# A change to a kernel

A Trainium2 kernel in raw Bass. Each change is traced through the code before it is run; then its result is given, and at the end why.

## The inputs

From the reference program:

~~~python
D_MODEL = 1024
BATCH = 1
SEQ = 512
DEPTH = 1
GRID_W = 64
MEM_LEN = 256
EPS = 1e-6
NEG_INF = -1e30
NA_HEADS = 8
NA_WIDTH = D_MODEL // 2
NA_HEAD_DIM = NA_WIDTH // NA_HEADS
NA_WIN_ROWS = 8
NA_WIN_COLS = 16
NA_QBLOCK_COLS = 16
NA_KBLOCK_COLS = NA_QBLOCK_COLS + NA_WIN_COLS
POOL_SIZES = (2, 4, 8, 16)
POOL_WIDTH = D_MODEL // 2
POOL_GROUP = POOL_WIDTH // len(POOL_SIZES)
XA_HEADS = 4
XA_WIDTH = D_MODEL // 2
XA_HEAD_DIM = XA_WIDTH // XA_HEADS
N_BRANCH = 3
IN_COLS = 3 * NA_WIDTH + POOL_WIDTH + XA_WIDTH + N_BRANCH * D_MODEL
PEER_HEADS = 8
PEER_KEYS = 128
PEER_EXPERTS = PEER_KEYS * PEER_KEYS
PEER_QDIM = 256
PEER_TOPK = 16
PEER_CHUNK = 64
kernel_name = 'hybrid_na_pool_memxattn_peer_encoder'
_drawn_inputs = setup_inputs
def setup_inputs(seed: int = 0) -> dict:
    key = jax.random.key(seed)
    ks = jax.random.split(key, 24)
    f32 = jnp.float32
    L = DEPTH
    def nrm(k, shape, scale):
        return jax.random.normal(k, shape, f32) * scale
    def gain(k, shape):
        return 1.0 + 0.05 * jax.random.normal(k, shape, f32)
    return {
        'x': nrm(ks[0], (BATCH, SEQ, D_MODEL), 1.0),
        'mem': nrm(ks[1], (BATCH, MEM_LEN, D_MODEL), 1.0),
        'mix_norm_g': gain(ks[2], (L, D_MODEL)),
        'mem_norm_g': gain(ks[3], (L, D_MODEL)),
        'w_in': nrm(ks[4], (L, D_MODEL, IN_COLS), D_MODEL ** -0.5),
        'gate_b': nrm(ks[5], (L, N_BRANCH * D_MODEL), 0.1),
        'w_mem_kv': nrm(ks[6], (L, D_MODEL, 2 * XA_WIDTH), D_MODEL ** -0.5),
        'na_q_g': gain(ks[7], (L, NA_HEAD_DIM)),
        'na_k_g': gain(ks[8], (L, NA_HEAD_DIM)),
        'na_rpb': nrm(ks[9], (L, NA_HEADS, 2 * NA_WIN_ROWS - 1, 2 * NA_WIN_COLS - 1), 0.5),
        'pool_w': nrm(ks[10], (L, len(POOL_SIZES), POOL_GROUP, POOL_GROUP), POOL_GROUP ** -0.5),
        'pool_scale': gain(ks[11], (L, POOL_WIDTH)),
        'xa_q_g': gain(ks[12], (L, XA_HEAD_DIM)),
        'xa_k_g': gain(ks[13], (L, XA_HEAD_DIM)),
        'w_branch_na': nrm(ks[14], (L, NA_WIDTH, D_MODEL), NA_WIDTH ** -0.5),
        'w_branch_pool': nrm(ks[15], (L, POOL_WIDTH, D_MODEL), POOL_WIDTH ** -0.5),
        'w_branch_xa': nrm(ks[16], (L, XA_WIDTH, D_MODEL), XA_WIDTH ** -0.5),
        'w_out': nrm(ks[17], (L, D_MODEL, D_MODEL), D_MODEL ** -0.5),
        'ffn_norm_g': gain(ks[18], (L, D_MODEL)),
        'peer_w_q': nrm(ks[19], (L, D_MODEL, PEER_HEADS * PEER_QDIM), D_MODEL ** -0.5),
        'peer_sub_keys': nrm(ks[20], (L, PEER_HEADS, 2, PEER_KEYS, PEER_QDIM // 2), (PEER_QDIM // 2) ** -0.5),
        'peer_u': nrm(ks[21], (L, PEER_EXPERTS, D_MODEL), D_MODEL ** -0.5),
        'peer_v': nrm(ks[22], (L, PEER_EXPERTS, D_MODEL), 0.5),
    }
def setup_inputs(seed=0):
    import zlib
    import numpy as np
    out = dict(_drawn_inputs(seed))
    spreads = {}
    factors = {'mem_norm_g': 3.691,
     'na_q_g': 3.702,
     'na_k_g': 3.868,
     'xa_q_g': 5.034,
     'xa_k_g': 4.423,
     'pool_scale': 3.396}
    for name, (base, spread) in spreads.items():
        noise = np.random.default_rng([zlib.crc32(name.encode()), seed]).standard_normal(out[name].shape)
        drawn = base * np.exp(spread * noise) if base else spread * noise
        out[name] = jnp.asarray(drawn.astype(out[name].dtype))
    for name, factor in factors.items():
        out[name] = (out[name] * factor).astype(out[name].dtype)
    return out
~~~

## The kernel

This version passes the check below. Parts that the changes do not touch are left out, as marked.

~~~python
import numpy as np
import concourse.bass as bass
from concourse import mybir
from concourse.alu_op_type import AluOpType as ALU
F32 = mybir.dt.float32
F32R = mybir.dt.float32r
U32 = mybir.dt.uint32
ACT = mybir.ActivationFunctionType
AX_X = mybir.AxisListType.X
P = 128
D = 1024
KD = D // P
T = 512
TT = T // P
M = 256
MT = M // P
W = 512
KW = W // P
NORM_EPS = 1e-6
MASKED = -1e30
GRID_R, GRID_C = 8, 64
# ... lines 22 to 36 left out
HALF = 512
# ... lines 38 to 44 left out
    for sem, value in waits:
# ... lines 46 to 49 left out
def bank4(bank):
    return bank[:].rearrange("p (a b) -> p a b", a=4)
N_KV, N_MIX, N_GATE, N_OUT, N_WQ = 2, 5, KD, 2, 4
FIRST_GATE = N_KV + N_MIX
FIRST_OUT = FIRST_GATE + N_GATE
FIRST_WQ = FIRST_OUT + N_OUT
LOADS = FIRST_WQ + N_WQ
PARTS = 4
NT = MT + TT
LAG = PARTS - 1
def is_gate(load):
    return FIRST_GATE <= load < FIRST_OUT
def count_pieces():
    pieces, done, ready, first = [], [], {}, []
    n = 0
    for load in range(LOADS):
        first.append(len(pieces))
        banks = MT if load < N_KV else 3 if is_gate(load) else TT
        for k in range(KD):
            pieces.append((load, k))
            if k == KD - 1:
                for i in range(banks):
# ... lines 72 to 76 left out
        if is_gate(load):
            for b in range(3):
                pieces.append((load, KD + b))
# ... lines 80 to 83 left out
PIECES, PIECE_DONE, BANK_READY, FIRST_PIECE = count_pieces()
def piece_source(mem_, p):
    load, k = PIECES[p]
    if is_gate(load):
        if k >= KD:
            return mem_["wbr_raw"][:, load % 2, (k - KD) * W:(k - KD + 1) * W]
        return mem_["wring"][:, load % 2, k * 3 * P:(k + 1) * 3 * P]
    return mem_["wring"][:, load % 2, k * W:(k + 1) * W]
def piece_loaded(eng, sem, p):
    load, k = PIECES[p]
    if k == 0:
        eng.wait_ge(sem["w_loaded"][load % 2], 16 * (load // 2 + 1))
    if k == KD:
        eng.wait_ge(sem["wbr_loaded"][load % 2], 16 * ((load - FIRST_GATE) // 2 + 1))
def round_piece(act, mem_, sem, p):
    piece_loaded(act, sem, p)
    if p >= PARTS:
        act.wait_ge(sem["pe_steps"], PIECE_DONE[p - PARTS])
    src = piece_source(mem_, p)
    act.activation(mem_["wr_part"][:, p % PARTS, 0:src.shape[1]], src, ACT.Copy).then_inc(sem["w_rounded"], 1)
def rest_of_piece(pool, mem_, sem, p):
    pool.wait_ge(sem["w_rounded"], p + 1)
    if p >= PARTS:
        pool.wait_ge(sem["pe_steps"], PIECE_DONE[p - PARTS])
    src = piece_source(mem_, p)
    n = src.shape[1]
    pool.tensor_tensor(mem_["wl_part"][:, p % PARTS, 0:n], src, mem_["wr_part"][:, p % PARTS, 0:n].bitcast(F32),
                       ALU.subtract).then_inc(sem["w_split"], 1)
def load_weights(sp, sem, mem_, io, n):
    if n >= 2:
        last = FIRST_PIECE[n - 1] - (3 if is_gate(n - 2) else 0)
# ... lines 115 to 120 stand in the diff
    return pe.matmul(out, a[1], b[0], start=False, stop=stop)
def piece_products(pe, mem_, sem, p, banks, lhs, rhs, free=None):
    load, k = PIECES[p]
    pe.wait_ge(sem["w_split"], p + 1)
    for i, bank in enumerate(banks):
        if free and k == 0:
            pe.wait_ge(sem["prod_copied"], free(i))
        last = three_passes(pe, bank, [lhs(i, n) for n in (0, 1)], [rhs(i, n) for n in (0, 1)],
                            k == 0, k == KD - 1)
        if k == KD - 1 or i == len(banks) - 1:
            last.then_inc(sem["pe_steps"], 1)
HALVES = [(0, 0), (1, 0), (0, 1), (1, 1)] + [(i, half) for i in range(MT, NT) for half in range(2)]
TILE_AT = [(0, 3), (0, 6), (1, 1), (1, 4)]
def split_turned(dve, mem_, sem, name, bank, gain, dst_r, dst_l, n):
    tmp = mem_["turned"][:, n % 2, :].rearrange("p (a b) -> p a b", a=4)
    dve.wait_ge(sem[name + "_turned"], n + 1)
    dve.tensor_tensor(tmp, bank4(bank), gain.unsqueeze(2).to_broadcast([P, 4, P]),
                      ALU.mult).then_inc(sem[name + "_gained"], 1)
    dve.wait_ge(sem[name + "_gained"], n + 1)
    dve.tensor_copy(dst_r, tmp).then_inc(sem[name + "_rounded"], 1)
    dve.wait_ge(sem[name + "_rounded"], n + 1)
    dve.tensor_tensor(dst_l, tmp, dst_r.bitcast(F32), ALU.subtract).then_inc(sem[name + "_split"], 1)
TURNS = 2 + 3 * TT
TURN_AT = [(4, 1), (4, 2), (4, 3), (4, 4), (4, 5), (4, 6), (5, 1), (5, 3), (5, 5), (5, 7),
# ... lines 145 to 154 stand in the diff
    ppad, pooled = mem_["ppad"], mem_["yT"][:, 1]
    xn = (mem_["xnr"], mem_["xnl"])
# ... lines 157 to 162 stand in the diff
        u -= XA_PAIRS
        h0 = 4 * (u % 4 // 2) + u % 2
        return True, u // 4, (h0, h0 + 2)
    def copied_before(load):
        return MT * min(load, N_KV) + TT * max(load - N_KV, 0)
    STAGES = [(MT * XA_H, XA_D), (TT * NA_H, NA_D), (TT * NA_H, NA_D), (TT * XA_H, XA_D)]
    GROUP0 = [0, 8, 40, 72]
    GAIN0 = [2 * NA_D + XA_D, 0, NA_D, 2 * NA_D]
    ROOT_AT = 4
    with nc.Block() as block:
        @block.sync
        def _(sp):
            for i in range(MT):
                sp.dma_start(x[:, i, :], io["mem"][i * P:(i + 1) * P, :]).then_inc(sem["x_loaded"][i], 16)
            sp.dma_start(mem_["consts"][:], io["consts"]).then_inc(sem["consts_loaded"], 16)
            load_weights(sp, sem, mem_, io, 0)
            for i in range(TT):
                sp.dma_start(x[:, MT + i, :], io["x"][i * P:(i + 1) * P, :]).then_inc(sem["x_loaded"][MT + i], 16)
            load_weights(sp, sem, mem_, io, 1)
            sp.dma_start(mem_["gains"][:], io["gains"]).then_inc(sem["gains_loaded"], 16)
            for n in range(2, FIRST_GATE):
                load_weights(sp, sem, mem_, io, n)
            for v in range(3):
# ... lines 186 to 197 stand in the diff
            def turn_halves(n0, count):
                for n in range(n0, n0 + count):
                    i, half = HALVES[n]
                    pe.wait_ge(sem["x_normed"], i + 1)
                    if n >= 2:
                        pe.wait_ge(sem["x_gained"], n - 1)
                    for q in range(4):
                        k = 4 * half + q
                        last = pe.transpose(bank4(turn_bank[n % 2])[:, q, :], x[:, i, k * P:(k + 1) * P], ident)
                    last.then_inc(sem["x_turned"], 1)
            def turn_heads(n):
                stage = 0 if n < 2 else 1 + (n - 2) // TT
                pe.wait_ge(sem["normed"], stage + 1)
                if n >= 2:
                    pe.wait_ge(sem["turn_copied"], n - 1)
                for q in range(4):
                    if n < 2:
                        src = kvmem[:, 0, q % 2, (2 * n + q // 2) * P:(2 * n + q // 2 + 1) * P]
                    else:
                        f = (n - 2) % TT
                        src = nraw[:, stage - 1, q, f * P:(f + 1) * P]
                    last = pe.transpose(bank4(turn_bank[n % 2])[:, q, :], src, ident)
# ... lines 220 to 222 left out
            for p in range(LAST):
                load, k = PIECES[p]
                rows = [w[:, p % PARTS, :] for w in wparts]
                free = (lambda i: copied_before(load - 1) + min(i, MT - 1 if load <= N_KV else TT) + 1) if load else None
# ... lines 227 to 230 left out
                if load < N_KV:
                    piece_products(pe, mem_, sem, p, [b[:] for b in prod_bank[0:MT]],
                                   lambda i, n: memn[n][:, k, i * P:(i + 1) * P], lambda i, n: rows[n], free)
                elif load < N_KV + 4:
                    piece_products(pe, mem_, sem, p, [b[:] for b in prod_bank],
                                   lambda i, n: xn[n][:, k, i * P:(i + 1) * P], lambda i, n: rows[n], free)
                else:
                    piece_products(pe, mem_, sem, p, [b[:] for b in prod_bank],
                                   lambda i, n: rows[n][:, i * P:(i + 1) * P], lambda i, n: xn[n][:, k, :], free)
# ... lines 240 to 244 left out
            def scores(u):
                if u == 0:
                    pe.wait_ge(sem["turn_copied"], TURNS)
                if u >= 2:
                    pe.wait_ge(sem["logits"], u - 1)
                na, i, heads = pair_of(u)
                for e, h in enumerate(heads):
                    if na:
                        rows = slice(64 * (h % 2), 64 * (h % 2) + 64)
                        lhsT = qkxT[rows, 0, h // 2, i * P:(i + 1) * P]
                        rhs = qkxT[rows, 1, h // 2, KEY0[i]:KEY0[i] + M]
                    else:
                        lhsT, rhs = qkxT[:, 2, h, i * P:(i + 1) * P], kmT[:, h, :]
                    last = pe.matmul(score_bank[u % 2][:, e * M:(e + 1) * M], lhsT, rhs, start=True, stop=True)
                last.then_inc(sem["scored"], 1)
            def turn(u):
                pe.wait_ge(sem["probs"], u + 1)
                if u >= 2:
                    pe.wait_ge(sem["probsT_copied"], u - 1)
                for q in range(4):
                    last = pe.transpose(bank4(turn_bank[u % 2])[:, q, :],
                                        mem_["prob"][:, u % 2, q * P:(q + 1) * P], ident)
                last.then_inc(sem["probsT"], 1)
            def values(u):
                pe.wait_ge(sem["probsT_copied"], u + 1)
                if u == 0:
                    pe.wait_ge(sem["prod_copied"], copied_before(FIRST_GATE))
                if u == XA_PAIRS:
                    pe.wait_ge(sem["vsh_loaded"], 32)
                if u >= 2:
                    pe.wait_ge(sem["mixed_copied"], u - 1)
                na, i, heads = pair_of(u)
                for e, h in enumerate(heads):
                    for q in range(2):
                        if na:
                            cols = slice(h * NA_D, (h + 1) * NA_D)
                            k0 = KEY0[i] // P + q
                            v = vna[:, k0, cols] if KEY0[i] % P == 0 else vsh[:, k0, cols]
                            out = out_bank[u % 2][64 * (h % 2):64 * (h % 2) + 64, e * P:(e + 1) * P]
                        else:
                            v = kvmem[:, 1, q, h * P:(h + 1) * P]
                            out = out_bank[u % 2][:, e * P:(e + 1) * P]
                        last = pe.matmul(out, v, mem_["probT"][:, u % 2, (2 * e + q) * P:(2 * e + q + 1) * P],
                                         start=(q == 0), stop=(q == 1))
                last.then_inc(sem["mixed"], 1)
            for s in range(PAIRS + 3):
                if s < PAIRS:
                    scores(s)
                if 0 <= s - 2 < PAIRS:
# ... lines 294 to 300 stand in the diff
                    pe.wait_ge(sem["pool_scaled"], g - 1)
                pe.matmul(pool_bank[g % 2][:], mem_["pool_w"][:, g, :], pooled[:, g, :],
                          start=True, stop=True).then_inc(sem["pool_mixed"], 1)
        @block.scalar
        def _(act):
            def square(i):
                act.wait_ge(sem["x_loaded"][i], 16)
                if i:
                    act.wait_ge(sem["x_squares"], i)
                act.activation(mem_["junk"][:], x[:, i, :], ACT.Square,
                               accum_out=mem_["ss"][:, i:i + 1]).then_inc(sem["x_squares"], 1)
                act.wait_ge(sem["x_squares"], i + 1)
                act.activation(mem_["sd"][:, i:i + 1], mem_["ss"][:, i:i + 1], ACT.Sqrt,
                               scale=1.0 / D, bias=mem_["eps"][:, 0:1]).then_inc(sem["x_roots"], 1)
            def copy_products(load):
                for i in range(MT if load < N_KV else TT):
                    act.wait_ge(sem["pe_steps"], BANK_READY[load, i])
                    src = prod_bank[i][:]
# ... lines 319 to 324 left out
                    else:
                        dst = ppad[:, i, PAD:PAD + T].rearrange("p (r c) -> p c r", c=GRID_C)
                        src = src.rearrange("p (c r) -> p c r", r=GRID_R)
                    if load == N_KV + 4 and i == 0:
                        act.wait_ge(sem["pads_cleared"], 1)
                    act.activation(dst, src, ACT.Copy).then_inc(sem["prod_copied"], 1)
                    if load == N_KV + 3:
                        act.wait_ge(sem["prod_copied"], copied_before(load) + i + 1)
                        act.sem_inc(sem["v_copied"], 1)
            def root(stage):
                n, dim = STAGES[stage]
                act.wait_ge(sem["sums"], stage + 1)
                g0 = GROUP0[stage]
                act.activation(mem_["gsd"][:, g0:g0 + n], mem_["gss"][:, g0:g0 + n], ACT.Sqrt,
                               scale=1.0 / dim, bias=mem_["eps"][:, 0:1]).then_inc(sem["roots"], 1)
            def copy_turn(n):
                act.wait_ge(sem["turn_ready"], n + 1)
                if n < 2:
                    dst = kmT[:, 2 * n:2 * n + 2, :].rearrange("p a b -> p (a b)")
                else:
                    dst = qkxT[:, (n - 2) // TT, (n - 2) % TT, :]
                act.activation(dst, turn_bank[n % 2][:], ACT.Copy).then_inc(sem["turn_copied"], 1)
            act.wait_ge(sem["eps_set"], 1)
# ... lines 348 to 355 stand in the diff
                for n, where in enumerate(TURN_AT):
                    if at == where:
                        copy_turn(n)
                if at and at[1] == KD - 1:
                    copy_products(at[0])
                if at and at[1] == ROOT_AT and N_KV <= at[0] < N_KV + 4:
                    root(at[0] - N_KV)
            for s in range(PAIRS + 4):
                if s < PAIRS:
                    act.wait_ge(sem["maxima"], s + 1)
                    if s >= 2:
                        act.wait_ge(sem["probsT"], s - 1)
                    for e in range(2):
                        last = act.activation(mem_["prob"][:, s % 2, e * M:(e + 1) * M],
                                              mem_["logit"][:, s % 2, e * M:(e + 1) * M], ACT.Exp,
                                              bias=mem_["nmax"][:, 2 * s + e:2 * s + e + 1], scale=1.0,
                                              accum_out=mem_["total"][:, 2 * s + e:2 * s + e + 1])
                    last.then_inc(sem["exps"], 1)
                u = s - 2
                if 0 <= u < PAIRS:
                    act.wait_ge(sem["probsT"], u + 1)
                    if u >= 2:
                        act.wait_ge(sem["mixed"], u - 1)
                    act.activation(mem_["probT"][:, u % 2, :], turn_bank[u % 2][:],
                                   ACT.Copy).then_inc(sem["probsT_copied"], 1)
                u = s - 4
# ... lines 382 to 388 stand in the diff
                        src = src[rows]
# ... lines 390 to 402 stand in the diff
                    pool.memset(ppad[:], 0.0).then_inc(sem["pads_cleared"], 1)
            rows = mem_["wsum"]
            step = 0
            for g in range(4):
                pool.wait_ge(sem["prod_copied"], copied_before(N_KV + 4) + g + 1)
                src = ppad[:, g, :]
                lo, hi = 0, T + 2 * PAD
                half = 1
                for level in range(g + 1):
                    shift_lo, shift_hi = (1, 0) if level == 0 else (half // 2, half // 2)
                    lo, hi = lo + shift_lo, hi - shift_hi
                    dst = rows[:, level % 2, :]
                    pool.tensor_tensor(dst[:, lo:hi], src[:, lo - shift_lo:hi - shift_lo],
                                       src[:, lo + shift_hi:hi + shift_hi], ALU.add).then_inc(sem["pool_step"], 1)
                    step += 1
                    pool.wait_ge(sem["pool_step"], step)
                    src = dst
                    half *= 2
                w = POOL[g]
                mean = rows[:, g % 2, PAD:PAD + T]
                pool.tensor_scalar(mean, mean, 1.0 / w, None, ALU.mult).then_inc(sem["pool_step"], 1)
                step += 1
                pool.wait_ge(sem["pool_step"], step)
                for e, cols in ((0, slice(0, PAD)), (1, slice(T - PAD, T))):
                    pool.tensor_tensor(mean[:, cols], mean[:, cols], mem_["edge"][:, g, e, :],
                                       ALU.mult).then_inc(sem["pool_step"], 1)
                    step += 1
                pool.wait_ge(sem["pool_step"], step)
                pool.tensor_tensor(pooled[:, g, :].rearrange("p (c r) -> p c r", r=GRID_R),
                                   mean.rearrange("p (r c) -> p c r", c=GRID_C),
# ... lines 433 to 438 stand in the diff
            source = [kvmem[:, 0], nraw[:, 0], nraw[:, 1], nraw[:, 2]]
            need = [MT, copied_before(N_KV + 1), copied_before(N_KV + 2), copied_before(N_KV + 3)]
            def normalise_tile(i):
                dve.wait_ge(sem["x_roots"], i + 1)
                dve.reciprocal(mem_["rstd"][:, i:i + 1], mem_["sd"][:, i:i + 1]).then_inc(sem["x_rstd"], 1)
                dve.wait_ge(sem["x_rstd"], i + 1)
                dve.tensor_scalar(x[:, i, :], x[:, i, :], mem_["rstd"][:, i:i + 1], None,
                                  ALU.mult).then_inc(sem["x_normed"], 1)
            def split_half(n):
                i, half = HALVES[n]
                g, dst, t0 = (mem_["mem_g"], memn, i * P) if i < MT else (mem_["mix_g"], xn, (i - MT) * P)
                where = (slice(None), slice(4 * half, 4 * half + 4), slice(t0, t0 + P))
                split_turned(dve, mem_, sem, "x", turn_bank[n % 2], g[:, 4 * half:4 * half + 4],
                             dst[0][where], dst[1][where], n)
            def sums(s):
                n, dim = STAGES[s]
                dve.wait_ge(sem["prod_copied"], need[s])
# ... lines 456 to 496 left out
            def logits(u):
# ... lines 498 to 501 left out
                out, src = mem_["logit"][:, u % 2, :], score_bank[u % 2][:]
                if na:
                    v = VARIANT[i]
                    dve.wait_ge(sem["masked"], v + 1)
                    dve.scalar_tensor_tensor(out.rearrange("p (a b) -> p a b", a=2),
                                             src.rearrange("p (a b) -> p a b", a=2), NA_D ** -0.5,
                                             bias[:, v, heads[0]:heads[1] + 1:2, :],
                                             ALU.mult, ALU.add).then_inc(sem["logits"], 1)
                else:
                    dve.tensor_scalar(out, src, XA_D ** -0.5, None, ALU.mult).then_inc(sem["logits"], 1)
                dve.wait_ge(sem["logits"], u + 1)
                dve.tensor_reduce(mem_["nmax"][:, 2 * u:2 * u + 2], out.rearrange("p (a b) -> p a b", a=2), AX_X,
                                  ALU.max, negate=True).then_inc(sem["maxima"], 1)
            def normalise(u):
                dve.wait_ge(sem["exps"], u + 1)
                dve.reciprocal(mem_["inv"][:, 2 * u:2 * u + 2], mem_["total"][:, 2 * u:2 * u + 2]
                               ).then_inc(sem["invs"], 1)
                dve.wait_ge(sem["invs"], u + 1)
                for e in range(2):
                    p = mem_["prob"][:, u % 2, e * M:(e + 1) * M]
                    last = dve.tensor_scalar(p, p, mem_["inv"][:, 2 * u + e:2 * u + e + 1], None, ALU.mult)
                last.then_inc(sem["probs"], 1)
            for s in range(PAIRS + 1):
                if s in (0, 2, 4):
                    add_mask(s // 2)
                if s < PAIRS:
                    logits(s)
                if s >= 1:
# ... lines 530 to 541 stand in the diff
            def load_branch(cc):
                if cc >= 2:
                    sp.wait_ge(sem["w_split"], FIRST_PIECE[FIRST_GATE + cc - 1])
                sp.dma_start(mem_["wbr_raw"][:, (FIRST_GATE + cc) % 2, :], io["w_branch"][cc]
                             ).then_inc(sem["wbr_loaded"][(FIRST_GATE + cc) % 2], 16)
            for cc in range(2):
                load_branch(cc)
            for cc in range(2, N_GATE):
                load_weights(sp, sem, mem_, io, FIRST_GATE + cc)
                load_branch(cc)
            for i in range(TT):
                sp.dma_start(h[:, i, :], io["x"][i * P:(i + 1) * P, :]).then_inc(sem["h_loaded"], 16)
            for n in range(FIRST_OUT, FIRST_WQ + 2):
                load_weights(sp, sem, mem_, io, n)
        @block.gpsimd
        def _(pool):
            for p in range(START, STOP):
                rest_of_piece(pool, mem_, sem, p)
        @block.tensor
        def _(pe):
            for p in range(START, STOP):
                load, k = PIECES[p]
# ... lines 564 to 570 stand in the diff
                                   lambda b, n: rows[n][:, b * P:(b + 1) * P], lambda b, n: xn[n][:, k, :])
                elif is_gate(load):
# ... lines 573 to 583 stand in the diff
                else:
                    half = load - FIRST_OUT
                    if k == 0 and half == 0:
                        pe.wait_ge(sem["merged_split"], KD)
                        pe.wait_ge(sem["gates"], 3 * N_GATE)
                        pe.wait_ge(sem["gated"], 3 * N_GATE)
                    piece_products(pe, mem_, sem, p, [b[:] for b in bank[4 * half:4 * half + 4]],
                                   lambda i, n: merged[n][:, k, i * P:(i + 1) * P], lambda i, n: rows[n])
# ... lines 592 to 599 stand in the diff
                        job = 3 * cc + b
# ... lines 601 to 615 stand in the diff
                cc, b = divmod(job, 3)
                dve.wait_ge(sem["gates"], job + 1)
                dve.wait_ge(sem["pe_steps"], BANK_READY[FIRST_GATE + cc, 3 + b])
                dst = merged32[:, cc, :] if b == 0 else tmp[:, b - 1, :]
                if b and cc:
                    dve.wait_ge(sem["merged"], 2 * (cc - 1) + b)
                dve.tensor_tensor(dst, branch_bank[job % 2][:], gate[:, job % 4, :],
                                  ALU.mult).then_inc(sem["gated"], 1)
                dve.wait_ge(sem["gated"], job + 1)
                if b:
                    if b == 2:
                        dve.wait_ge(sem["merged"], 2 * cc + 1)
                    dve.tensor_tensor(merged32[:, cc, :], merged32[:, cc, :], dst,
                                      ALU.add).then_inc(sem["merged"], 1)
                if b == 2:
                    dve.wait_ge(sem["merged"], 2 * cc + 2)
                    dve.tensor_copy(merged[0][:, cc, :], merged32[:, cc, :]).then_inc(sem["merged_rounded"], 1)
                    dve.wait_ge(sem["merged_rounded"], cc + 1)
                    dve.tensor_tensor(merged[1][:, cc, :], merged32[:, cc, :], merged[0][:, cc, :].bitcast(F32),
                                      ALU.subtract).then_inc(sem["merged_split"], 1)
            dve.wait_ge(sem["h_loaded"], 16 * TT)
            for n in range(2 * TT):
                half, i = divmod(n, TT)
                dve.wait_ge(sem["pe_steps"], BANK_READY[FIRST_OUT + half, i])
                part = h[:, i, half * HALF:(half + 1) * HALF]
                dve.tensor_tensor(part, part, bank[4 * half + i][:], ALU.add).then_inc(sem["h_added"], 1)
def stage_query(nc, sem, mem_, io):
    bank, ident = mem_["bank"], mem_["ident"]
    turn_bank = bank[6:8]
    h = mem_["h"]
    hn, qpT = (mem_["hnr"], mem_["hnl"]), mem_["qpT"]
    wparts = (mem_["wr_part"], mem_["wl_part"])
    START, STOP = FIRST_PIECE[FIRST_WQ], FIRST_PIECE[LOADS]
    with nc.Block() as block:
        @block.sync
        def _(sp):
            sp.dma_start(mem_["keysT"][:], io["keysT"]).then_inc(sem["keys_loaded"], 16)
            for n in range(2, N_WQ):
                load_weights(sp, sem, mem_, io, FIRST_WQ + n)
            assert (LOADS - 2) % 2 == 1
            sp.wait_ge(sem["w_split"], FIRST_PIECE[LOADS - 1])
# ... lines 657 to 659 left out
        def _(pool):
            for p in range(START, STOP):
                rest_of_piece(pool, mem_, sem, p)
        @block.scalar
        def _(act):
# ... lines 665 to 672 left out
            for p in range(START, STOP + LAG):
                if p < STOP:
                    round_piece(act, mem_, sem, p)
                load, k = PIECES[p - LAG] if p - LAG >= START else (0, 0)
                if load >= FIRST_WQ and k == KD - 1:
                    for i in range(4):
                        act.wait_ge(sem["pe_steps"], BANK_READY[load, i])
                        act.activation(qpT[:, 4 * (load - FIRST_WQ) + i, :], bank[4 * ((load - FIRST_WQ) % 2) + i][:],
                                       ACT.Copy).then_inc(sem["query_copied"], 1)
# ... lines 682 to 700 left out
        def _(pe):
# ... lines 702 to 713 left out
            for p in range(START, STOP):
                load, k = PIECES[p]
                n = load - FIRST_WQ
                rows = [w[:, p % PARTS, :] for w in wparts]
                if k == 0 and n >= 2:
                    pe.wait_ge(sem["query_copied"], 4 * (n - 1))
                piece_products(pe, mem_, sem, p, [b[:] for b in bank[4 * (n % 2):4 * (n % 2) + 4]],
                               lambda i, e: rows[e][:, i * P:(i + 1) * P], lambda i, e: hn[e][:, k, :])
# ... lines 722 to 726 left out
def hidden_products(pe, mem_, sem, s, c, part=0, parts=1):
# ... lines 728 to 731 left out
    out = mem_["bank"][s][:]
    for d in range(part * KD // parts, (part + 1) * KD // parts):
# ... lines 734 to 736 left out
        last = pe.matmul(out, ul[:, s, cols], hnr[:, d, :], start=False, stop=(d == KD - 1))
    if part == parts - 1:
        last.then_inc(sem["hidden"], 1)
def round_u(act, mem_, sem, s, c, loads):
    held(act, (sem["u_loaded"][s], 16 * loads), (sem["hidden"], c + 1))
    act.activation(mem_["ur"][:, s, :], mem_["uraw"][:, s, :], ACT.Copy).then_inc(sem["u_rounded"], 1)
# ... lines 743 to 750 left out
def early_gelu(act, mem_, sem, s, c, half):
    held(act, (sem["hidden"], c + 3), (sem["hid_stored"][s], 16 * half + 16))
    act.activation(mem_["act"][:, s, :], mem_["bank"][s][:], ACT.Gelu).then_inc(sem["gelus"], 1)
# ... lines 754 to 759 left out
def stage_select(nc, sem, mem_, io):
    bank, ident = mem_["bank"], mem_["ident"]
    qpT, keysT, selT = mem_["qpT"], mem_["keysT"], mem_["selT"]
    score_bank, turn_bank = bank[2:6], bank[6]
# ... lines 764 to 769 left out
    with nc.Block() as block:
# ... lines 771 to 784 left out
        def _(pe):
            pe.sem_inc(sem["hidden"], 2)
            pe.wait_ge(sem["keys_loaded"], 16)
            for n in range(4 * TT):
                i, b = divmod(n, 4)
# ... lines 790 to 805 left out
        def _(act):
# ... lines 807 to 809 left out
            for n in range(4 * TT):
                act.wait_ge(sem["scores_ready"], n + 1)
                nc.scalar.activation(scores[:, n // 4, 4 * (n % 4):4 * (n % 4) + 4, :], bank4(score_bank[n % 4]),
                                     ACT.Copy).then_inc(sem["scores_copied"], 1)
                if n == 3:
                    act.wait_ge(sem["scores_copied"], 4)
                    nc.scalar.activation(score[:], scores[:, 0], ACT.Copy).then_inc(sem["score_ready"], 1)
            def turn(i, is_last):
                for k in range(SELECT_PRE):
                    if k == SCORE_AFTER and not is_last:
                        held(act, (sem["scores_used"], i + 1), (sem["scores_copied"], 4 * TT))
                        nc.scalar.activation(score[:], scores[:, bass.ds(i + 1, 1)].rearrange("p a f n -> p (a f) n"),
                                             ACT.Copy).then_inc(sem["score_ready"], 1)
# ... lines 823 to 829 left out
                nc.scalar.activation(selT[:, :, bass.ds(i * P, P)], bank4(turn_bank)[:, 0:3, :],
                                     ACT.Copy).then_inc(sem["turn_room"], 1)
# ... lines 832 to 835 left out
        def _(dve):
# ... lines 837 to 903 left out
            assert count[0] == PER_TILE
def stage_table(nc, sem, mem_, io):
    bank = mem_["bank"]
    table_bank = bank[2:6]
# ... lines 908 to 914 left out
    with nc.Block() as block:
# ... lines 916 to 947 left out
        def _(act):
            act.sem_inc(sem["table_room"], 4)
            with act.Fori(0, NTB // 2) as it:
                for s in range(PER):
# ... lines 952 to 962 left out
                    b, t0 = divmod(s * STEP, TB)
                    nc.scalar.activation(block_[:, b, :, t0:t0 + STEP],
                                         bank4(table_bank[s % 4]).rearrange("p t i -> p i t"),
                                         ACT.Copy).then_inc(sem["table_room"], 1)
# ... lines 967 to 978 left out
def stage_experts(nc, sem, mem_, io):
    bank = mem_["bank"]
    hid_bank, sum_bank = bank[0:2], bank[2:6]
# ... lines 982 to 998 left out
    assert LIVE_GROUPS % 2 == 0 and (GROUPS - LIVE_GROUPS) % 2 == 0
    def place(g, live):
        return g + PRE // GC if live else g - LIVE_GROUPS
    with nc.Block() as block:
# ... lines 1003 to 1048 left out
        def _(act):
            def step(g, par, k, live, edge):
# ... lines 1051 to 1059 left out
                nc.scalar.activation(vr[:, par, k, :], vraw[:, s, :], ACT.Copy).then_inc(sem["v_rounded"], 1)
# ... lines 1061 to 1068 left out
        def _(dve):
            def add_sum(j, n):
                dve.wait_ge(sem["summed"], n + 1 + TILES)
                i, half = divmod(j, 2)
# ... lines 1073 to 1105 left out
        def _(pe):
            def sum_tile(j, n, par):
                pe.wait_ge(sem["sum_room"], n + 1)
                i, half = divmod(j, 2)
                out = sum_bank[j % 4][:]
                rows, cols = slice(i * P, (i + 1) * P), slice(half * HALF, (half + 1) * HALF)
                for k in range(GC):
                    nc.tensor.matmul(out, wr[:, par, k, rows], vr[:, par, k, cols], start=(k == 0), stop=False)
                    nc.tensor.matmul(out, wr[:, par, k, rows], vl[:, par, k, cols], start=False, stop=False)
                    last = nc.tensor.matmul(out, wl[:, par, k, rows], vr[:, par, k, cols],
# ... lines 1116 to 1133 left out
def build(nc, io):
    names = """consts_loaded eps_set x_squares x_roots x_rstd x_normed x_turned x_gained x_rounded x_split
        gains_loaded pool_loaded pe_steps w_rounded w_split prod_copied v_copied vsh_loaded normed turn_ready
        turn_copied scored logits maxima exps invs probs probsT probsT_copied mixed mixed_copied pads_cleared
        pool_step pooled pool_mixed pool_scaled squares sums roots grstds scaled masked gates gated merged
        merged_rounded merged_split y_rounded y_split h_loaded h_added keys_loaded query_copied h_squares
# ... lines 1140 to 1143 left out
    sem = {n: nc.alloc_semaphore(n) for n in names}
    for n, k in (("x_loaded", NT), ("w_loaded", 2), ("wbr_loaded", 2), ("bias_loaded", 3), ("table_stored", 2),
                 ("u_loaded", 2), ("hid_stored", 2), ("hid_loaded", 2), ("v_loaded", 2), ("tab_loaded", 2)):
        sem[n] = [nc.alloc_semaphore(f"{n}{i}") for i in range(k)]
    m = {"bank": [nc.alloc_psum_tensor(f"bank{i}", [P, HALF], F32) for i in range(8)]}
    def at(kb, name, shape, dtype=F32):
        m[name] = sbuf(nc, name, shape, dtype, kb)
    at(0, "wring", [P, 2, KD * W])
    at(186, "wr_part", [P, PARTS, W], F32R)
    at(194, "wl_part", [P, PARTS, W], F32R)
# ... lines 1154 to 1168 left out
    at(32, "memnr", [P, KD, M], F32R)
    at(40, "memnl", [P, KD, M], F32R)
    at(48, "xnr", [P, KD, T], F32R)
    at(64, "xnl", [P, KD, T], F32R)
    at(80, "yT", [P, 3, KW, T])
    at(104, "nraw", [P, 3, TT, W])
    at(104, "bias", [P, 3, NA_H, M])
    at(128, "vna", [P, TT, W])
    at(136, "vsh", [P, 3, W])
    at(142, "kvmem", [P, 2, MT, W])
    at(150, "qkxT", [P, 3, KW, T])
    at(174, "kmT", [P, XA_H, M])
    at(178, "tmp", [P, TT * W])
    at(178, "logit", [P, 2, 2 * M])
    at(182, "prob", [P, 2, 2 * M])
    at(32, "ppad", [P, 4, T + 2 * PAD])
    at(40.25, "wsum", [P, 2, T + 2 * PAD])
    at(44.5, "pool_w", [P, 4, P])
    at(46.5, "stats", [P, 3 * 2 * PAIRS])
    m["nmax"], m["total"], m["inv"] = (m["stats"][:, 2 * i * PAIRS:2 * (i + 1) * PAIRS] for i in range(3))
    at(202, "gains", [P, 2 * NA_D + 2 * XA_D])
# ... lines 1190 to 1196 stand in the diff
    at(140, "merged", [P, KD, T])
    at(140, "ml", [P, KD, T], F32R)
    at(156, "gate", [P, 4, T])
    at(164, "gtmp", [P, 2, T])
    at(168, "mr", [P, KD, T], F32R)
    at(48, "hnr", [P, KD, T], F32R)
    at(64, "hnl", [P, KD, T], F32R)
    at(96, "qpT", [P, HP, T])
    at(128, "hn", [P, 2, D])
    at(136, "junk2", [P, D])
    at(140, "keysT", [P, HP, KEYS])
    at(80, "selT", [P, 3, T])
    at(86, "best", [P, HP, TOPK])
# ... lines 1210 to 1246 left out
CONSTS = [("ident", P), ("iota", P), ("edge", 4 * 2 * PAD), ("mix_g", KD), ("mem_g", KD), ("ffn_g", KD),
          ("gate_b", 3 * KD), ("pool_scale", KW), ("mask", 3 * KCOLS)]
# ... lines 1249 to 1265 left out
def rpb_windows(rpb):
    c, r = np.arange(P) // GRID_R, np.arange(P) % GRID_R
    kc, kr = np.arange(M) // GRID_R, np.arange(M) % GRID_R
# ... lines 1269 to 1274 left out
def kernel(x, mem, mix_norm_g, mem_norm_g, w_in, gate_b, w_mem_kv, na_q_g, na_k_g, na_rpb,
# ... lines 1276 to 1287 left out
    def rows(v):
# ... lines 1289 to 1295 left out
    gates = gates.reshape(KD, P, 3, KD, P).transpose(3, 1, 0, 2, 4).reshape(KD, P, KD * 3 * P)
    consts = np.concatenate([
        np.eye(P, dtype=f32), np.broadcast_to(np.arange(P, dtype=f32), (P, P)), edge, per_feature(mix_norm_g),
        per_feature(mem_norm_g), per_feature(ffn_norm_g), per_feature(gate_b), per_feature(pool_scale), mask], axis=1)
    by_column = arr(x).reshape(GRID_R, GRID_C, D).transpose(1, 0, 2).reshape(T, D)
    ins = {
# ... lines 1302 to 1304 left out
        "gains": np.concatenate([rows(na_q_g), rows(na_k_g), rows(xa_q_g), rows(xa_k_g)], axis=1),
        "bias": rpb_windows(arr(na_rpb)[0]),
        "pool_w": arr(pool_w)[0].transpose(1, 0, 2),
        "w_branch": np.stack([arr(b)[0].reshape(KW, P, KD, P) for b in (w_branch_na, w_branch_pool, w_branch_xa)])
        .transpose(3, 2, 0, 1, 4).reshape(KD, P, 3 * KW * P),
        "keysT": arr(peer_sub_keys)[0].reshape(HP, KEYS, P).transpose(2, 0, 1),
        "u": arr(peer_u)[0].reshape(KEYS, KEYS, KD, P).transpose(1, 3, 2, 0).reshape(KEYS, P, D),
# ... lines 1312 to 1318 left out
    io = {n: nc.dram_tensor(f"in_{n}", a.shape, F32, kind="ExternalInput").ap() for n, a in ins.items()}
    io["w"] = [io[f"w{n}"] for n in range(LOADS)]
    io["out"] = nc.dram_tensor("out_h", (T, D), F32, kind="ExternalOutput").ap()
    io["hid"] = nc.dram_tensor("hidden_spilled", (PRE, P, T), F32, kind="Internal").ap()
    io["table"] = nc.dram_tensor("table_spilled", (P, NTB, KEYS * TB), F32, kind="Internal").ap()
# ... lines 1324 to 1327 left out
~~~

## The check

Each version is built for the chip and then run in the instruction-level simulator with its race detector on. The run must end, and the outputs must be finite and agree with the reference within bounds. A version can fail by a data race, a semaphore race, a deadlock, NaN or inf, wrong values, a read of memory that it has not written, or a refusal by the build. The simulator fills memory that was never written with NaN and refuses most reads of bytes that still belong to an earlier tile. The race detector takes semaphore waits and drains, with what follows from them, as order. Queue order serves between TensorE's matmuls and transposes, except in the row-tile case below; on another engine it does not order a compute instruction's write after an earlier compute instruction's read, whatever the distance. It also counts as data races, when nothing orders them, two engines on one PSUM bank and 32-partition quadrant, reads included; two matmuls from different row tiles of one tiling mode into one bank and quadrant; and two Pool instructions in which different Q7 cores both read or both write the same 16 partitions, the cores being counted from each operand's start partition. A wait on an engine's compute instruction covers its earlier compute instructions. Most reads of SBUF or PSUM bytes last written under another tensor's name are refused, padding included.

## Change 1, to the kernel above

~~~diff
--- before.py
+++ after.py
@@ -115,6 +115,8 @@
         sp.wait_ge(sem["w_split"], last)
     src = io["w"][n]
     sp.dma_start(mem_["wring"][:, n % 2, 0:src.shape[1]], src).then_inc(sem["w_loaded"][n % 2], 16)
+def gate_banks(bank, cc):
+    return [bank[1:4], [bank[0], bank[4], bank[5]]][cc % 2]
 def three_passes(pe, out, a, b, start, stop):
     pe.matmul(out, a[0], b[0], start=start, stop=False)
     pe.matmul(out, a[0], b[1], start=False, stop=False)
@@ -145,10 +147,12 @@
            (6, 1), (6, 3), (6, 5), (6, 7)]
 XA_PAIRS = TT * XA_H // 2
 PAIRS = XA_PAIRS + NJ * NA_H // 2
+GATE_EVERY = 3
 def stage_attend(nc, sem, mem_, io):
     bank, ident = mem_["bank"], mem_["ident"]
     prod_bank, turn_bank, score_bank = bank[0:4], bank[4:6], bank[6:8]
-    out_bank, pool_bank = bank[0:2], bank[2:4]
+    out_bank, pool_bank = [bank[0][:, 2 * P * n:2 * P * (n + 1)] for n in range(2)], bank[6:8]
+    gate_bank = gate_banks(bank, 0)
     x = mem_["xbuf"]
     nraw, kvmem, vna, vsh = mem_["nraw"], mem_["kvmem"], mem_["vna"], mem_["vsh"]
     qkxT, kmT, yT, bias = mem_["qkxT"], mem_["kmT"], mem_["yT"], mem_["bias"]
@@ -157,6 +161,7 @@
     memn = (mem_["memnr"], mem_["memnl"])
     wparts = (mem_["wr_part"], mem_["wl_part"])
     LAST = FIRST_PIECE[FIRST_GATE]
+    assert KD == LAG + 5
     def pair_of(u):
         if u < XA_PAIRS:
             return False, u // 2, (2 * (u % 2), 2 * (u % 2) + 1)
@@ -186,12 +191,12 @@
                 sp.wait_ge(sem["turn_ready"], 2 + TT * (v + 1))
                 sp.dma_start(bias[:, v], io["bias"][:, v]).then_inc(sem["bias_loaded"][v], 16)
                 if v == 0:
+                    load_weights(sp, sem, mem_, io, FIRST_GATE)
                     sp.dma_start(mem_["pool_w"][:], io["pool_w"]).then_inc(sem["pool_loaded"], 16)
             sp.wait_ge(sem["v_copied"], TT)
             sp.dma_start(vsh[0:64, :, :], vna[64:128, 0:3, :]).then_inc(sem["vsh_loaded"], 16)
             sp.dma_start(vsh[64:128, :, :], vna[0:64, 1:4, :]).then_inc(sem["vsh_loaded"], 16)
-            for n in (FIRST_GATE, FIRST_GATE + 1):
-                load_weights(sp, sem, mem_, io, n)
+            load_weights(sp, sem, mem_, io, FIRST_GATE + 1)
             sp.wait_ge(sem["vsh_loaded"], 32)
         @block.tensor
         def _(pe):
@@ -294,7 +299,14 @@
                     turn(s - 2)
                 if 0 <= s - 3 < PAIRS:
                     values(s - 3)
+                k, off = divmod(s, GATE_EVERY)
+                if off == 1 and k < KD:
+                    p = LAST + k
+                    rows = [w[:, p % PARTS, :] for w in wparts]
+                    piece_products(pe, mem_, sem, p, [b[:] for b in gate_bank],
+                                   lambda b, n: rows[n][:, b * P:(b + 1) * P], lambda b, n: xn[n][:, k, :])
             pe.wait_ge(sem["pool_loaded"], 16)
+            pe.wait_ge(sem["logits"], PAIRS)
             for g in range(4):
                 pe.wait_ge(sem["pooled"], g + 1)
                 if g >= 2:
@@ -348,8 +360,7 @@
             for i in range(MT):
                 square(i)
             for p in range(LAST + LAG):
-                if p < LAST:
-                    round_piece(act, mem_, sem, p)
+                round_piece(act, mem_, sem, p)
                 if 1 <= p <= TT:
                     square(MT + p - 1)
                 at = PIECES[p - LAG] if p >= LAG else None
@@ -382,7 +393,7 @@
                 if 0 <= u < PAIRS:
                     act.wait_ge(sem["mixed"], u + 1)
                     na, i, heads = pair_of(u)
-                    src = out_bank[u % 2][:, 0:2 * P].rearrange("p (a b) -> p a b", a=2)
+                    src = out_bank[u % 2].rearrange("p (a b) -> p a b", a=2)
                     if na:
                         rows = slice(64 * (heads[0] % 2), 64 * (heads[0] % 2) + 64)
                         dst = yT[rows, 0, heads[0] // 2:heads[0] // 2 + 2, i * P:(i + 1) * P]
@@ -390,13 +401,16 @@
                     else:
                         dst = yT[:, 2, heads[0]:heads[0] + 2, i * P:(i + 1) * P]
                     act.activation(dst, src, ACT.Copy).then_inc(sem["mixed_copied"], 1)
+                k, off = divmod(s, GATE_EVERY)
+                if off == 1 and k + LAG < KD:
+                    round_piece(act, mem_, sem, LAST + LAG + k)
             for g in range(4):
                 act.wait_ge(sem["pool_mixed"], g + 1)
                 act.activation(yT[:, 1, g, :], pool_bank[g % 2][:], ACT.Copy,
                                scale=mem_["pool_scale"][:, g:g + 1]).then_inc(sem["pool_scaled"], 1)
         @block.gpsimd
         def _(pool):
-            for p in range(LAST):
+            for p in range(LAST + LAG):
                 rest_of_piece(pool, mem_, sem, p)
                 if p == FIRST_PIECE[N_KV + 1]:
                     pool.wait_ge(sem["pe_steps"], BANK_READY[N_KV - 1, MT - 1])
@@ -433,6 +447,8 @@
                                    ppad[:, g, PAD:PAD + T].rearrange("p (r c) -> p c r", c=GRID_C),
                                    ALU.subtract).then_inc(sem["pooled"], 1)
                 pool.wait_ge(sem["pooled"], g + 1)
+                rest_of_piece(pool, mem_, sem, LAST + LAG + g)
+            rest_of_piece(pool, mem_, sem, LAST + LAG + 4)
         @block.vector
         def _(dve):
             tmp = mem_["tmp"]
@@ -530,12 +546,12 @@
                     normalise(s - 1)
 def stage_merge(nc, sem, mem_, io):
     bank = mem_["bank"]
-    gate_bank, branch_bank = bank[0:6], bank[6:8]
+    branch_bank = bank[6:8]
     xn = (mem_["xnr"], mem_["xnl"])
     y32, y = mem_["yT"], (mem_["yr"], mem_["yl"])
     gate, merged32, merged, h = mem_["gate"], mem_["merged"], (mem_["mr"], mem_["ml"]), mem_["h"]
     wparts = (mem_["wr_part"], mem_["wl_part"])
-    START, STOP = FIRST_PIECE[FIRST_GATE], FIRST_PIECE[FIRST_WQ]
+    START, STOP = FIRST_PIECE[FIRST_GATE] + KD, FIRST_PIECE[FIRST_WQ]
     with nc.Block() as block:
         @block.sync
         def _(sp):
@@ -564,7 +580,7 @@
                 cc = load - FIRST_GATE
                 rows = [w[:, p % PARTS, :] for w in wparts]
                 if is_gate(load) and k < KD:
-                    banks = gate_bank[3 * (cc % 2):3 * (cc % 2) + 3]
+                    banks = gate_banks(bank, cc)
                     if k == 0 and cc >= 2:
                         pe.wait_ge(sem["gates"], 3 * (cc - 1))
                     piece_products(pe, mem_, sem, p, [b[:] for b in banks],
@@ -573,11 +589,11 @@
                     b = k - KD
                     job = 3 * cc + b
                     pe.wait_ge(sem["w_split"], p + 1)
-                    if cc == 0:
-                        pe.wait_ge(sem["y_split"], b + 1)
                     if job >= 2:
                         pe.wait_ge(sem["gated"], job - 1)
                     for q in range(KW):
+                        if cc == 0:
+                            pe.wait_ge(sem["y_split"], KW * b + q + 1)
                         last = three_passes(pe, branch_bank[job % 2][:], [r[:, q * P:(q + 1) * P] for r in rows],
                                             [t[:, b, q, :] for t in y], q == 0, q == KW - 1)
                     last.then_inc(sem["pe_steps"], 1)
@@ -592,8 +608,11 @@
         @block.scalar
         def _(act):
             for p in range(START, STOP):
+                load, k = PIECES[p]
+                if p < START + 3:
+                    for q in range(KW):
+                        act.activation(y[0][:, k - KD, q], y32[:, k - KD, q], ACT.Copy).then_inc(sem["y_rounded"], 1)
                 round_piece(act, mem_, sem, p)
-                load, k = PIECES[p]
                 if is_gate(load) and k == KD + 2:
                     cc = load - FIRST_GATE
                     for b in range(3):
@@ -601,15 +620,15 @@
                         act.wait_ge(sem["pe_steps"], BANK_READY[load, b])
                         if job >= 4:
                             act.wait_ge(sem["gated"], job - 3)
-                        act.activation(gate[:, job % 4, :], gate_bank[3 * (cc % 2) + b][:], ACT.Sigmoid,
+                        act.activation(gate[:, job % 4, :], gate_banks(bank, cc)[b][:], ACT.Sigmoid,
                                        bias=mem_["gate_b"][:, b * KD + cc:b * KD + cc + 1],
                                        scale=1.0).then_inc(sem["gates"], 1)
         @block.vector
         def _(dve):
-            for b in range(3):
-                dve.tensor_copy(y[0][:, b], y32[:, b]).then_inc(sem["y_rounded"], 1)
-                dve.wait_ge(sem["y_rounded"], b + 1)
-                dve.tensor_tensor(y[1][:, b], y32[:, b], y[0][:, b].bitcast(F32),
+            for n in range(3 * KW):
+                b, q = divmod(n, KW)
+                dve.wait_ge(sem["y_rounded"], n + 1)
+                dve.tensor_tensor(y[1][:, b, q], y32[:, b, q], y[0][:, b, q].bitcast(F32),
                                   ALU.subtract).then_inc(sem["y_split"], 1)
             tmp = mem_["gtmp"]
             for job in range(3 * N_GATE):
@@ -1190,7 +1209,7 @@
     at(205.375, "gss", [P, 88])
     at(205.75, "gsd", [P, 88])
     at(206.125, "grstd", [P, 88])
-    at(186, "probT", [P, 2, 2 * M])
+    at(142, "probT", [P, 2, 2 * M])
     at(80, "yl", [P, 3, KW, T], F32R)
     at(104, "yr", [P, 3, KW, T], F32R)
     at(128, "wbr_raw", [P, 2, 3 * KW * P])
~~~

### Trace

**Step 1. The diff in order.**
- `gate_banks`: cc even gives banks 1, 2, 3; cc odd gives banks 0, 4, 5.
- `GATE_EVERY = 3`. `out_bank` becomes two 256-column halves of bank 0, `pool_bank` becomes banks 6 and 7, and the attend `gate_bank` is banks 1 to 3. An assert on `KD` is added.
- SP: the load of `FIRST_GATE` moves after bias 0, and the load of `FIRST_GATE + 1` stays after `vsh`.
- PE: gate pieces run inside the pair loop at s = 3k+1. A `logits` wait is added before the pool matmuls.
- ACT: pieces are rounded up to LAST+LAG-1 in the first loop, then five more in the pair loop. The copy of `out_bank` reads a half bank.
- Pool: pieces up to LAST+LAG-1, then one after each pool group, then a final one.
- Merge: START moves by KD. The banks come from `gate_banks`. `y_rounded` moves to ACT and, like `y_split`, counts 12 slices.
- `probT` moves from 186 to 142.

**Step 2. Numbers.** FIRST_GATE = 7 and LAST = 56. Load 7 has gate pieces 56 to 63 and branch pieces 64 to 66, so START = 64. The assert is 8 == 3+5, true. `copied_before(7)` = 4 + 20 = 24.

**Step 3. Does load 7 arrive for ACT at p = 56?** The slot is 7 % 2 = 1, and `piece_loaded` waits for 16*(3+1) = 64, which loads 1, 3, 5 and 7 supply. SP first waits `turn_ready` 6, whose turns lie at load 4, and `w_split` >= FIRST_PIECE[6] = 48. Pieces up to 47 are split before ACT needs 56. That wait also covers the old readers of slot 1. Load 8 waits `w_split` 56 and uses slot 0. No cycle appears here.

**Step 4. Can the piece ring deadlock?** ACT rounds 59, 60, 61, 62, 63 at s = 1, 4, 7, 10, 13, and these wait for PE pieces 55 to 59. PE runs 56 to 59 at s = 1, 4, 7, 10. Pool splits 56 to 58 before its groups, 59 to 62 after groups 0 to 3, then 63. PE piece 59 at s = 10 needs Pool after group 0, which depends only on `prod_copied`. ACT at s = 13 needs PE s = 10, which needs ACT s = 9 for `probsT_copied` 8. Every arrow points backwards, so the counts close.

**Step 5. `probT` at 142.** Its size is 2*512*4 = 4 KiB, so 142 to 146, which is `kvmem[:, 0]`. The values use `kvmem[:, 1]` at 146 to 150. The last PE reader of `kvmem[:, 0]` is `turn_heads` for n < 2. ACT writes `probT` only after `probsT`, behind `scores(0)` and its `turn_copied` wait. The bytes are first written under the new name by ACT and then read by PE, so this closes. The slots of `wr_part` at 186 are free of it.

**Step 6. Who protects banks 1 to 3 when gate piece 56 starts?** ACT reads `prod_bank` 0 to 3 for load 6 in `copy_products(6)` at p = 58, when `at` is (6, 7). In that trip `copy_turn(13)` comes first and the copies follow.

PE at s = 0 runs `scores(0)`, which waits `turn_copied` 14, met by `copy_turn(13)`. At s = 1 it runs `scores(1)`, with no wait on u < 2. Neither `turn` nor `values` runs yet. Then gate piece 56 waits `w_split` 57, which follows from ACT's `round_piece` at p = 56. Its `free` is None, so `piece_products` has no `prod_copied` wait.

The wait on `copied_before(FIRST_GATE)` = 24 stands in `values(0)`, which PE reaches only at s = 3. So the start=True matmul into bank 1 is not ordered after ACT's read of bank 1, nor those into banks 2 and 3 after theirs. Lines 240 to 244 are left out; on the printed lines the order is missing. Both sides use all four quadrants. This would be a PSUM race, and possibly lost pool columns too.

**Step 7. Does one bank for both `out_bank` halves hold?** Take u = 1, a memory pair. PE at s = 4 runs `scores(4)`, `turn(2)`, `values(1)`. `values(1)` waits `probsT_copied` 2, given by ACT at s = 3, and has no `mixed_copied` wait since u < 2. It writes bank 0, columns 256 to 511, on all 128 partitions.

ACT at s = 4 copies u = 0. Beforehand it has waited `maxima` 5, `probsT` 3 and `mixed` 1. These cover `scores(4)`, `turn(2)` and `values(0)`, all issued before `values(1)`. ACT then reads bank 0, columns 0 to 255, on all partitions. PE does not wait for `mixed_copied` 1 before `values(1)`, and ACT does not wait for `mixed` 2 before the copy.

A middle trip, u = 5: PE waits `mixed_copied` 4, so copies 0 to 3 are done, while copy 4 may overlap `values(5)`. The PSUM page of the Trainium skill says a collision goes by bank and quadrant, and that disjoint columns of one bank still collide. The printed waits thus leave TensorE and ScalarE unordered on bank 0 from u = 1 through the memory pairs.

In the window pairs, heads h0 = 4*(u%4//2)+u%2 alternate parity, so successive pairs use rows 0 to 63 and 64 to 127, which are different quadrants. That half of the loop escapes, except at the changeover: `values(8)` on rows 0 to 63 against copy 7 on all rows.

Could lines 498 to 501 supply an order through DVE? ACT's `maxima` 5 comes from `logits(4)`. A wait there on `mixed` 2, or on a later PE increment, would be needed; nothing printed suggests one.

**Step 8. The tail of PE.** `pool_bank` is now the score banks. PE waits `logits` PAIRS, so DVE's reads of both are finished before the pool matmuls. That closes.

**Step 9. Merge.** ACT rounds slice n = 4b+q, increments `y_rounded`, and DVE waits n+1 before writing `yl` over `yT` in place, so DVE's write follows ACT's read. PE waits `y_split` 4b+q+1 per slice. ACT reads the cc = 0 gates from banks 1 to 3, matching the attend stage, and cc = 1 uses 0, 4, 5, apart from branch banks 6 and 7. Load 9 waits `w_split` 67-3 = 64, the end of the gate pieces. No fault is seen.

**Step 10. Weighing.** Two places lack order: gate piece 56 against the load 6 copies on banks 1 to 3, and `values(u)` against ACT's copy of u-1 in bank 0. The first is met earlier but has unseen lines nearby; the second rests on nearly all printed waits and recurs for all memory pairs. Both are accesses by two engines to one bank and quadrant, and the race detector does not need them to coincide. No deadlock or name fault precedes them. The forecast is a data race.

Verdict before the run: it fails with a data race (chance of passing: 4 in 100).

### Result

The version failed with a data race.

~~~text
PsumBankConflict: PSUM bank conflict (core 0): PE WRITE(bank1) and the earlier Activation READ(bank1) both use PSUM bank 1, partitions 0-31, and nothing orders them: the earlier instruction is Activation instruction #111 and engine PE is only synchronized with Activation instructions through #109.
Prior Instruction I-1673 : ACT Activation wait:S[pe_steps]>=71 out=[dt.float32@ppad_76_set+536:[[2112, 128], [1, 64], [64, 8]]] in=[dt.float32@bank1_set:[[512, 128], [1, 512]], 0, 1, 0] func=ActivationFunctionType.Copy  update:S[prod_copied]++1
Current Instruction I-988 :  PE Matmult wait:S[w_split]>=57 out=[dt.float32@bank1_set:[[512, 128], [1, 512]]] in=[dt.float32r@xnr_63_set:[[4096, 128], [1, 512]], dt.float32r@wr_part_50_set:[[2048, 128], [1, 128]]] start_tensor_calc=True stop_tensor_calc=False tile_size=(128, 128) tile_position=(0, 0) 
~~~

## Trying a fix

Step 6 found it: Activation #111 reads bank1 for load 6, PE's matmul waits only w_split>=57, and PE knows Activation through #109. Gate piece 56 needs prod_copied 24. Step 7's bank 0 overlap is the same slip; values(u) needs mixed_copied u, since no other bank is free.

~~~diff
--- before.py
+++ after.py
@@ -277,6 +277,6 @@
                 if u == XA_PAIRS:
                     pe.wait_ge(sem["vsh_loaded"], 32)
-                if u >= 2:
-                    pe.wait_ge(sem["mixed_copied"], u - 1)
+                if u >= 1:
+                    pe.wait_ge(sem["mixed_copied"], u)
                 na, i, heads = pair_of(u)
                 for e, h in enumerate(heads):
@@ -305,5 +305,6 @@
                     rows = [w[:, p % PARTS, :] for w in wparts]
                     piece_products(pe, mem_, sem, p, [b[:] for b in gate_bank],
-                                   lambda b, n: rows[n][:, b * P:(b + 1) * P], lambda b, n: xn[n][:, k, :])
+                                   lambda b, n: rows[n][:, b * P:(b + 1) * P], lambda b, n: xn[n][:, k, :],
+                                   lambda b: copied_before(FIRST_GATE))
             pe.wait_ge(sem["pool_loaded"], 16)
             pe.wait_ge(sem["logits"], PAIRS)
~~~

All 24 product copies precede ACT's pair loop, so the first wait closes banks 1 to 3 without a cycle. In trip u+3, ACT's copy of u-1 needs only scores(u+3), turn(u+1) and values(u-1), all issued by PE before values(u), and the rounding of a gate piece follows the copy. So the tighter bank 0 wait also closes. The remaining risk is a further fault in the moved buffers or the merge slices, which no run has reached. Chance of passing: 85 in 100.

The patched version passed the check.

The run confirms that the patched version passes in the simulator; it was not run on a chip. The patch cures both faults by ordering the accesses. The bank 0 hunk had no run of its own, so its need rests on recount. It gives up the overlap of `values(u)` with the copy of pair u-1, also between window pairs in different quadrants, where the old wait served. The early gate products stay.

## Why change 1 failed

The deciding rule stands in the check: two engines on one PSUM bank and quadrant need order, reads included. The Trainium skill's PSUM page agrees. It serves for bank 0 as well, since disjoint columns of one bank still collide.

Before the change gate products ran only in the merge block, and the `prod_copied` wait in `values(0)` came before any reuse of the product banks. The two `out_bank` halves were separate banks.

On a chip an overlap raises `PSUM_COLLISION` and corrupts reads, and an early matmul overwrites uncopied pool columns. The failing version was not run on a chip.

The trace in hindsight. Step 6 decided the case and holds. Its reserve about left-out lines 240 to 244 is settled by the message, which shows PE synchronized only through #109.

Step 7's second fault stands on recount of the printed waits. It still depends on the unseen lines 498 to 501 holding no wait that covers `values(u)`, and no run tests it: the first stopped earlier, and the patched version does not have it, since `values(u)` now waits for `mixed_copied` u.

To carry over. When matmuls are moved earlier into banks that another engine still evacuates, find the wait that covered the last copy and check that it, or another wait that covers that copy, comes before the new first write in that queue. A wait on the weights' readiness frees the output bank only where it follows from the copy itself or from a compute instruction or drain that the copying engine issues after the copy; here `w_split` 57 follows from a rounding that ACT issues before it. When two buffers are folded into one bank, a wait that allowed one copy to lag no longer serves where the two share a quadrant.
